# A change to a kernel

A Trainium2 kernel in Tile. Each change is traced through the code before it is run; then its result is given, and at the end why.

## The inputs

From the reference program:

~~~python
D_MODEL = 1024
BATCH = 1
SEQ = 128
DEPTH = 1
DEC_BATCH = 1
DEC_SEQ = 256
PAST_LEN = 128
GRID_W = 64
N_DIR = 2
N_BRANCH = 3
N_ADA = 9
D_FF = 2816
CONV_K = 3
EPS = 1e-6
S5_WIDTH = 512
S5_GROUP = 16
S5_GROUPS = S5_WIDTH // S5_GROUP
S5_STATE = 64
SSD_WIDTH = 512
SSD_HEADDIM = 64
SSD_HEADS = SSD_WIDTH // SSD_HEADDIM
SSD_GROUPS = 2
SSD_STATE = 64
SSD_CHUNK = 128
SSD_CONV_DIM = SSD_WIDTH + 2 * SSD_GROUPS * SSD_STATE
DN_HEADS = 4
DN_DK = 128
DN_DV = 128
DN_QK = DN_HEADS * DN_DK
DN_V = DN_HEADS * DN_DV
DN_CHUNK = 64
DN_CONV_DIM = 2 * DN_QK + DN_V
IN_SEGMENTS = (S5_WIDTH, SSD_WIDTH, SSD_CONV_DIM, N_DIR * SSD_HEADS, DN_CONV_DIM, N_DIR * DN_HEADS, N_DIR * DN_HEADS, DN_V, N_BRANCH * D_MODEL)
IN_WIDTH = sum(IN_SEGMENTS)
IN_SPLITS = tuple(int(s) for s in np.cumsum(IN_SEGMENTS)[:-1])
kernel_name = 'hybrid_s5_ssd_deltanet_diffusion_step'
~~~

The reference program's inputs, by name, type and shape:

~~~text
x_prompt: float32 [1, 128, 1024]
x_sample: float32 [1, 256, 1024]
state_s5_re: float32 [1, 1, 2, 32, 64]
state_s5_im: float32 [1, 1, 2, 32, 64]
state_ssd: float32 [1, 1, 2, 8, 64, 64]
state_dn: float32 [1, 1, 2, 4, 128, 128]
c: float32 [1, 1024]
c_ctx: float32 [1024]
ada_w: float32 [1, 1024, 9216]
ada_b: float32 [1, 9216]
norm_g: float32 [1, 3, 1024]
ffn_wi: float32 [1, 2, 1024, 5632]
ffn_wo: float32 [1, 2, 2816, 1024]
w_in: float32 [1, 1024, 6944]
s5_lam_re: float32 [1, 2, 32, 64]
s5_lam_im: float32 [1, 2, 32, 64]
s5_log_dt: float32 [1, 2, 32]
s5_b_re: float32 [1, 2, 32, 64, 16]
s5_b_im: float32 [1, 2, 32, 64, 16]
s5_c_re: float32 [1, 2, 32, 16, 64]
s5_c_im: float32 [1, 2, 32, 16, 64]
s5_d: float32 [1, 512]
s5_glu: float32 [1, 2, 512, 1024]
ssd_conv_w: float32 [1, 3, 768]
ssd_conv_b: float32 [1, 768]
ssd_dt_bias: float32 [1, 2, 8]
ssd_a_log: float32 [1, 2, 8]
ssd_d: float32 [1, 8]
ssd_norm_g: float32 [1, 512]
ssd_w_out: float32 [1, 512, 1024]
dn_conv_w: float32 [1, 3, 1536]
dn_dt_bias: float32 [1, 2, 4]
dn_a_log: float32 [1, 2, 4]
dn_norm_g: float32 [1, 128]
dn_w_out: float32 [1, 512, 1024]
w_out: float32 [1, 1024, 1024]
final_norm_g: float32 [1024]
~~~

## The kernel

This version passes the check below. Parts that the changes do not touch are left out, as marked.

~~~python
from contextlib import ExitStack
import numpy as np
import concourse.bass as bass
import concourse.tile as tile
from concourse import mybir
from concourse._compat import with_exitstack
from concourse.masks import make_identity
F32 = mybir.dt.float32
FR = mybir.dt.float32r
I32 = mybir.dt.int32
BF16 = mybir.dt.bfloat16
AF = mybir.ActivationFunctionType
ALU = mybir.AluOpType
AX = mybir.AxisListType
PSUM = bass.MemoryType.PSUM
DRAM = bass.MemoryType.DRAM
P = 128
D = 1024
KD = 8
T = 384
TC = 128
DFF = 2816
NF = 22
NH = 11
EPS = 1e-6
# ... lines 26 to 29 left out
RAWB = 3
HLB = 2
NW4 = 3
NSG = 2
NPM = 2
GK = ()
NSC = 0
NEARLY = (0, 0, 2, 1, 2)
NYF = 3
ROOT = True
# ... lines 40 to 42 left out
NPS = 2
NPC = 1
CHPS = "BCBA"
NAR = 6
VSEC = (2, 3, 4, 8)
TSEC = (5, 6, 7)
TW = T + 2
HALVES = ((0, 0, TC), (1, TC, T))
SMALL_SHAPES = {
# ... lines 52 to 55 left out
SMALL = list(SMALL_SHAPES)
NFIRST = 3
def pack(inp):
# ... lines 59 to 66 left out
    rows = aw[:, :, list(VSEC)]
# ... lines 68 to 87 left out
    def two(s, d):
        r = np.concatenate([s[0, 0], d[0, 0], s[0, 1], d[0, 1]])
        return c(np.broadcast_to(r, (P, 24)))
# ... lines 91 to 107 left out
    o["dmask"] = c(np.tile(np.eye(32, 16, dtype=np.float32), (4, 1)))
# ... lines 109 to 120 left out
    o["id64"] = c(np.tile(np.eye(64, dtype=np.float32), (2, 1)))
    o["eye16"] = c(np.broadcast_to(np.eye(16, dtype=np.float32).reshape(256), (P, 256)))
    small = [o.pop(n).reshape(P, -1) for n in SMALL]
# ... lines 124 to 127 left out
def tile_hybrid(ctx: ExitStack, tc: tile.TileContext, a, o):
    nc = tc.nc
    V, S, G, PE = nc.vector, nc.scalar, nc.gpsimd, nc.tensor
    const = ctx.enter_context(tc.tile_pool(name="const", bufs=1))
    wst = ctx.enter_context(tc.tile_pool(name="wst", bufs=1))
    tmp = ctx.enter_context(tc.tile_pool(name="tmp", bufs=2))
    small = ctx.enter_context(tc.tile_pool(name="small", bufs=2))
    b6 = ctx.enter_context(tc.tile_pool(name="b6", bufs=NB6))
    psd = ctx.enter_context(tc.tile_pool(name="psd", bufs=3, space=PSUM))
    psm = ctx.enter_context(tc.tile_pool(name="psm", bufs=3, space=PSUM))
    def psD(shape):
        return psd.tile(shape, F32, name="ps_d", tag="ps_d")
    def psA(shape):
        return psm.tile(shape, F32, name="ps_m", tag="ps_m", bufs=NPM)
    def psB(shape):
        return psm.tile(shape, F32, name="ps_s", tag="ps_s", bufs=NPS)
    def psC(shape):
        return psm.tile(shape, F32, name="ps_c", tag="ps_c", bufs=NPC)
    ident = const.tile([P, P], F32, name="ident")
    make_identity(nc, ident)
    ones = const.tile([P, P], F32, name="ones")
    G.memset(ones, 1.0)
    acc = small.tile([P, T], F32, name="acc", tag="acc", bufs=1)
    xv = [t[:, q] for t in (b6.tile([P, 4, T], F32, name="x1", tag="b6") for _ in range(2)) for q in range(4)]
    for m in range(KD):
        nc.sync.dma_start(out=xv[m], in_=a["x"][:, m, :])
    sv, smalls = {}, []
    for q, names in enumerate((SMALL[:NFIRST], SMALL[NFIRST:])):
        t = const.tile([P, sum(int(np.prod(SMALL_SHAPES[n])) for n in names)], F32, name=f"smalls{q}")
        smalls.append(t)
        at = 0
# ... lines 159 to 170 left out
    c32 = const.tile([P, KD, 32], F32, name="c32")
    G.memset(c32, 0.0)
    S.activation(c32[:, :, 0:2], cond, AF.Silu)
    mod = const.tile([P, 72, 2], F32, name="mod")
    def big(nm, shape=(3, 512)):
        t = b6.tile([P, 4 * TW], F32, name=nm, tag="b6")[:, 0:1536]
        if len(shape) == 2:
            return t.rearrange("p (a b) -> p a b", b=shape[1])
        return t.rearrange("p (a b c) -> p a b c", b=shape[1], c=shape[2])
    def blocks(nm, n, dt=F32):
        out = []
        while len(out) < n:
            t = b6.tile([P, 4, T], dt, name=nm, tag="b6")
            out += [t[:, q] for q in range(min(4, n - len(out)))]
        return out
    def ada_first(ap, n):
        pt = psm.tile([P, 512], F32, name="ps_m", tag="ps_m", bufs=NPM)
        for q in range(4):
            raw = ap.tile([P, 2, 512], F32, name="araw1", tag="araw", bufs=NAR)
# ... lines 190 to 195 left out
        rows = ap.tile([P, 512], F32, name="arows", tag="arows", bufs=1)
        S.copy(rows, pt)
        pt2 = psm.tile([P, 4, 4, 32], F32, name="ps_m", tag="ps_m", bufs=NPM)
        for b in range(4):
            PE.transpose(pt2[:, b].rearrange("p g r -> p (g r)"), rows[:, b * P:b * P + P], ident)
        t = small.tile([P, 2, 2, 2], F32, name="at", tag="at")
# ... lines 202 to 206 left out
    def ada_cols(s, rowp):
        for n in range(4):
            pt = psD([P, 256])
            for h in range(2):
                raw = wst.tile([P, 4, 256], F32, name="wraw", tag="wraw", bufs=RAWB)
# ... lines 212 to 221 left out
            t = small.tile([P, 2, 2], F32, name="at3", tag="at3")
# ... lines 223 to 226 left out
    def ada_rest(ap, secs, after=None, bufs=NAR):
        cb = ap.tile([P, 2, D], F32, name="cb")
# ... lines 229 to 232 left out
        for s in secs:
            t = small.tile([P, KD, 2], F32, name="at2", tag="at2")
            for b in range(KD):
                raw = ap.tile([P, D], F32, name="araw", tag="araw", bufs=bufs)
                nc.sync.dma_start(out=raw, in_=a["ada2"][VSEC.index(s), b])
                for e in range(2):
                    junk = ap.tile([P, D], BF16, name="ajunk", tag="ajunk", bufs=1)
# ... lines 240 to 243 left out
    def msec(s):
        return mod[:, 8 * s:8 * s + 8, :]
    def split_w(dram, nk, w=P, into=None):
        raw = wst.tile([P, nk, w], F32, name="wraw", tag="wraw", bufs=RAWB)
        nc.sync.dma_start(out=raw, in_=dram)
        hi, lo = into or (wst.tile([P, nk, w], FR, name=n, tag=n, bufs=HLB) for n in ("whi", "wlo"))
        S.copy(hi, raw)
        V.tensor_tensor(lo, raw, hi.bitcast(F32), op=ALU.subtract)
        return hi, lo
    def mm3(pt, w, xh, xl, k0, nk, start, stop):
        hi, lo = w
        for k in range(nk):
            PE.matmul(pt, hi[:, k, :], xh[k0 + k], start=start and k == 0, stop=False)
            PE.matmul(pt, hi[:, k, :], xl[k0 + k], start=False, stop=False)
            PE.matmul(pt, lo[:, k, :], xh[k0 + k], start=False, stop=stop and k == nk - 1)
    def rsqrt(y, x, root=False):
        t = small.tile(list(x.shape), F32, name="rsq", tag=f"rsq{x.shape[-1]}_{len(x.shape)}")
# ... lines 261 to 266 left out
        h = small.tile(list(x.shape), F32, name="rsh", tag=f"rsh{x.shape[-1]}_{len(x.shape)}")
        V.tensor_scalar(h, x, -0.5, None, op0=ALU.mult)
        for _ in range(1 if root else 3):
# ... lines 270 to 272 left out
    def sq_add(acc, xv, m):
        if m == 0:
            S.activation(acc, xv[0], AF.Square)
            return
        s = tmp.tile([P, T], F32, name="sq", tag="t384", bufs=NT3)
        S.activation(s, xv[m], AF.Square)
        V.tensor_tensor(acc, acc, s, op=ALU.add)
    def rstd_bcast(acc, width, copy=True, ps=None, rest=(), root=False):
# ... lines 281 to 285 left out
        r = small.tile([P, 3], F32, name="rs", tag="rs")
        V.tensor_scalar(r, st, 1.0 / width, EPS, op0=ALU.mult, op1=ALU.add)
        y = small.tile([P, 3], F32, name="ry", tag="ry")
# ... lines 289 to 294 left out
        rb = small.tile([P, T], F32, name="rb", tag="rb", bufs=1)
        S.copy(rb, pb)
        return rb
    def mod_scale(n, ks=slice(0, KD), r=None):
        r = small.tile([P, KD, 2], F32, name="mscale", tag="mscale") if r is None else r
        V.scalar_tensor_tensor(r[:, ks], msec(3 * n + 1)[:, ks], 1.0,
                               ng[:, n, ks].unsqueeze(2).to_broadcast([P, ks.stop - ks.start, 2]),
                               op0=ALU.add, op1=ALU.mult)
        return r
    def scaled(n):
        sc, sh = mod_scale(n), msec(3 * n)
        parts = [[b6.tile([P, 4, TW], FR, name=nm, tag="b6") for _ in range(2)] for nm in ("xh", "xl")]
# ... lines 307 to 309 left out
        xh, xl = ([t[k // 4][:, k % 4] for k in range(KD)] for t in parts)
        def step(xv, k):
            for e, s0, s1 in HALVES:
                S.activation(xh[k][:, s0:s1], xv[k][:, s0:s1], AF.Identity, scale=sc[:, k, e:e + 1])
                V.scalar_tensor_tensor(xl[k][:, s0:s1], xv[k][:, s0:s1], sc[:, k, e:e + 1],
                                       xh[k][:, s0:s1].bitcast(F32), op0=ALU.mult, op1=ALU.subtract)
        return xh, xl, sc, step
    def modnorm(rb, sc, xv, n, sections=None):
        hh, hl = blocks("hh", KD, FR), blocks("hl", KD, FR)
        sh = msec(3 * n)
        for k in range(KD):
# ... lines 321 to 323 left out
            t = tmp.tile([P, T], F32, name="nt", tag="t384", bufs=NT3)
# ... lines 325 to 332 left out
    def shifts(pt):
        t = small.tile([P, 2], F32, name="shc", tag="shc", bufs=4)
        V.tensor_copy(t, pt[:, T:TW])
        return t
    def ffn(f, xv, hh, hl, fill, rb=None, done=None, early=(), fill2=None):
        early = list(early)
        tw = T if rb is None else TW
        for part in range(2):
            gh, gl = blocks("gh", NH, FR), blocks("gl", NH, FR)
            for j in range(NH):
# ... lines 343 to 347 left out
                sa = tmp.tile([P, T], F32, name="sa", tag="t384", bufs=NT3)
                g = tmp.tile([P, T], F32, name="g", tag="t384", bufs=NT3)
# ... lines 350 to 366 left out
            if part == 0:
                gate = small.tile([P, KD, 2], F32, name="gate", tag="gate")
                V.tensor_scalar(gate, msec(2 if f == 0 else 8), 0.5, None, op0=ALU.mult)
            for m in range(KD):
                py = psd.tile([P, T], F32, name="ps_d", tag="ps_d")
# ... lines 372 to 380 left out
                if part == 1:
                    if m == 0:
                        acc = small.tile([P, T], F32, name="acc", tag="acc", bufs=1)
# ... lines 384 to 388 left out
    dram = ctx.enter_context(tc.tile_pool(name="dram", bufs=1, space=DRAM))
    dX = dram.tile([KD, P, T], F32, name="dX")
    dS = dram.tile([8, P, 2, 4, P], F32, name="dS")
    dE = dram.tile([8, P, 2, 2, 2, P], F32, name="dE")
    dK = dram.tile([4, 2, 4, 32, 240], F32, name="dK")
    dU = dram.tile([512, 8, 48], F32, name="dU")
    dL = dram.tile([2, 3, 4, P, 64], F32, name="dL")
    dI = dram.tile([2, 2, 3, 4, P, 64], F32, name="dI")
    dM = dram.tile([KD, 3, P, T], F32, name="dM")
    dZ = dram.tile([3, P, 512], F32, name="dZ")
    mu = const.tile([P, 2, 2, 32], F32, name="mu")
    def cmul(eng, out_r, out_i, xr, xi, yr, yi, t1, t2, neg_i=False):
        eng.tensor_tensor(out_r, xr, yr, op=ALU.mult)
        eng.tensor_tensor(t1, xi, yi, op=ALU.mult)
        eng.tensor_tensor(out_r, out_r, t1, op=ALU.subtract)
        eng.tensor_tensor(out_i, xr, yi, op=ALU.mult)
        eng.tensor_tensor(t2, xi, yr, op=ALU.mult)
        if neg_i:
            eng.scalar_tensor_tensor(out_i, out_i, -1.0, t2, op0=ALU.mult, op1=ALU.subtract)
        else:
            eng.tensor_tensor(out_i, out_i, t2, op=ALU.add)
    def s5_params(sp, after):
        lre, lim = sv["s5lam_re"], sv["s5lam_im"]
        n = [0]
        def t32():
            n[0] += 1
            return sp.tile([P, 32], F32, name=f"s5t{n[0]}")
        dt, mag, th, nn, rr, ab, sn, cs = (t32() for _ in range(8))
        S.activation(dt, sv["s5dt"], AF.Exp)
        V.tensor_tensor(mag, lre, dt, op=ALU.mult)
        S.activation(mag, mag, AF.Exp)
        V.tensor_tensor(th, lim, dt, op=ALU.mult)
        big = 12582912.0
# ... lines 422 to 435 left out
        pw = sp.tile([P, 2, 10, 32], F32, name="pw")
# ... lines 437 to 440 left out
        ta = sp.tile([P, 4, 32], F32, name="pwa")
        tb = sp.tile([P, 4, 32], F32, name="pwb")
# ... lines 443 to 447 left out
        V.tensor_scalar(mu[:, 1, 0], pw[:, 1, 8], -1.0, None, op0=ALU.mult)
        V.tensor_copy(mu[:, 1, 1], pw[:, 0, 8])
        den, t1, t2, cr, ci, lm = (t32() for _ in range(6))
        V.tensor_tensor(den, lre, lre, op=ALU.mult)
        V.tensor_tensor(t1, lim, lim, op=ALU.mult)
        V.tensor_tensor(den, den, t1, op=ALU.add)
# ... lines 454 to 456 left out
        V.tensor_tensor(cr, lm, lre, op=ALU.mult)
        V.tensor_tensor(t1, li, lim, op=ALU.mult)
        V.tensor_tensor(cr, cr, t1, op=ALU.add)
        V.tensor_tensor(cr, cr, den, op=ALU.mult)
        V.tensor_tensor(ci, li, lre, op=ALU.mult)
        V.tensor_tensor(t2, lm, lim, op=ALU.mult)
        V.tensor_tensor(ci, ci, t2, op=ALU.subtract)
        V.tensor_tensor(ci, ci, den, op=ALU.mult)
        bb = sp.tile([P, 2, 32, 32], F32, name="bb")
        G.memset(bb, 0.0)
        braw = sp.tile([P, 2, 32, 16], F32, name="braw")
        V.tensor_copy(braw[:, 0, 0, 0:1], after[:, 0:1])
        nc.sync.dma_start(out=braw, in_=a["s5b"])
        craw = sp.tile([P, 2, 32, 16], F32, name="craw")
        V.tensor_copy(craw[:, 0, 0, 0:1], after[:, 0:1])
        nc.sync.dma_start(out=craw, in_=a["s5c"])
        b12 = sp.tile([P, 1280], F32, name="tt", tag="tt")
# ... lines 474 to 476 left out
        pq = sp.tile([P, 2, 10, 32], F32, name="pq")
        pb = sp.tile([P, 2, 8, 32], F32, name="pb")
# ... lines 479 to 483 left out
    def s5_tables(sp, b, bb, craw, pq, pb):
        g0 = 4 * b
        gs = slice(g0, g0 + 4)
        E = sp.tile([P, 2, 4, 10, 16], F32, name="tE", bufs=1)
        B = sp.tile([P, 2, 4, 8, 16], F32, name="tB", bufs=1)
        def pv(t, ri, n):
            return t[:, ri, :, gs].rearrange("p k g -> p g k").unsqueeze(3).to_broadcast([P, 4, n, 16])
        def cv(t, ri, n):
            return t[:, ri, gs, 0:16].unsqueeze(2).to_broadcast([P, 4, n, 16])
        def outer(dst, co, pq, n):
            t = sp.tile([P, 1280], F32, name="tt", tag="tt")[:, 0:128 * n].rearrange("p (r g k i) -> p r g k i", r=2, g=4, i=16)
            for ri in range(2):
                V.tensor_tensor(dst[:, ri], cv(co, 0, n), pv(pq, ri, n), op=ALU.mult)
                V.tensor_tensor(t[:, ri], cv(co, 1, n), pv(pq, ri, n), op=ALU.mult)
            V.tensor_tensor(dst[:, 0], dst[:, 0], t[:, 1], op=ALU.subtract)
            return t
        t = outer(E, craw, pq, 10)
        V.scalar_tensor_tensor(E[:, 1], E[:, 1], -1.0, t[:, 0], op0=ALU.mult, op1=ALU.subtract)
        for j in range(2):
            for ri in range(2):
                nc.sync.dma_start(out=dE[2 * (b % 4) + j, :, b // 4, ri],
                                  in_=E[:, ri, 2 * j:2 * j + 2, 1:9, :].rearrange("p g k o -> p g (k o)"))
        yield
        t = outer(B, bb, pb, 8)
        V.tensor_tensor(B[:, 1], B[:, 1], t[:, 0], op=ALU.add)
        st = sp.tile([P, 2, 4, P], F32, name="tS", bufs=1)
        for ri in range(2):
            pt = psm.tile([P, 4, P], F32, name="ps_m", tag="ps_m", bufs=NPM)
            for g in range(4):
                PE.transpose(pt[:, g], B[:, ri, g].rearrange("p s i -> p (s i)"), ident)
            S.copy(st[:, ri], pt)
        nc.sync.dma_start(out=dS[b], in_=st)
        pf = psm.tile([P, P], F32, name="ps_m", tag="ps_m", bufs=NPM)
        pr = psm.tile([P, P], F32, name="ps_m", tag="ps_m", bufs=NPM)
        for ri in range(2):
            for g in range(4):
                for pt, r0, k0 in ((pf, 0, 0), (pr, 64, 2)):
                    PE.matmul(pt[32 * g:32 * g + 32, :], bb[r0:r0 + 64, ri, g0 + g, :],
                              E[r0:r0 + 64, ri, g, k0:k0 + 8, :].rearrange("p k o -> p (k o)"),
                              start=ri == 0, stop=ri == 1, tile_position=(r0, 32 * g))
        kc = sp.tile([P, 240], F32, name="tK", bufs=2)
        S.copy(kc[:, 0:128], pr)
        V.tensor_tensor(kc[:, 112:128], kc[:, 112:128], pf[:, 0:16], op=ALU.add)
        V.scalar_tensor_tensor(kc[:, 112:128], sv["dmask"], sv["s5d"][:, b:b + 1], kc[:, 112:128],
                               op0=ALU.mult, op1=ALU.add)
        S.copy(kc[:, 128:240], pf[:, 16:128])
        nc.sync.dma_start(out=dK[b % 4, b // 4].rearrange("g i c -> (g i) c"), in_=kc)
        yield
    tri, lev, id64 = sv["tri"], sv["lev"], sv["id64"]
    LE, GE, GT, LT = (tri[:, n, :] for n in range(4))
    INCL, STRICT = (LE, GE), (GT, LT)
    def dense_in(blk, hh, hl, tw=T, ps=psD):
        pt = ps([P, tw])
        mm3(pt, split_w(a["win"][blk], KD), hh, hl, 0, KD, True, True)
        return pt
    def unscaled(dst, pt, rb):
        n = dst.shape[0]
        V.tensor_tensor(dst, pt[0:n, 0:T], rb[0:n], op=ALU.mult)
        b = shifts(pt)
        for e, s0, s1 in HALVES:
            S.activation(dst[:, s0:s1], dst[:, s0:s1], AF.Identity, bias=b[0:n, e:e + 1])
    def scalars(mp, xh, xl, rb):
        pt = psB([P, TW])
        mm3(pt, split_w(a["wsm"], KD), xh, xl, 0, KD, True, True)
        row = mp.tile([32, T], F32, name="smrow")
        unscaled(row, pt, rb)
        p2 = psm.tile([P, 3, 32], F32, name="ps_m", tag="ps_m", bufs=NPM)
        for x in range(3):
            PE.transpose(p2[:, x, :], row[:, x * P:x * P + P], ident[0:32, 0:32])
        z, e, r, z2, p, da = (mp.tile([P, 3, 24], F32, name=f"sm{n}") for n in "zerypd")
        V.tensor_tensor(z, p2[:, :, 0:24], sv["dtb"].unsqueeze(1).to_broadcast([P, 3, 24]), op=ALU.add)
        V.scalar_tensor_tensor(e, z, -1.0, z, op0=ALU.mult, op1=ALU.min)
        S.activation(e, e, AF.Exp)
        beta = mp.tile([P, 3, 8], F32, name="beta")
        S.activation(beta, p2[:, :, 24:32], AF.Exp, scale=-1.0)
        nal = mp.tile([P, 24], F32, name="nal")
        S.activation(nal, sv["alog"], AF.Exp)
        V.tensor_scalar(beta, beta, 1.0, None, op0=ALU.add)
        V.reciprocal(beta, beta)
        V.tensor_scalar(r, e, 2.0, None, op0=ALU.add)
        V.reciprocal(r, r)
        V.tensor_tensor(e, e, r, op=ALU.mult)
        V.tensor_tensor(z2, e, e, op=ALU.mult)
# ... lines 567 to 569 left out
        V.scalar_tensor_tensor(p, p, 1.0, e, op0=ALU.add, op1=ALU.mult)
        V.tensor_scalar(z, z, 0.0, None, op0=ALU.max)
        sp = mp.tile([P, 3, 24], F32, name="spl")
        V.scalar_tensor_tensor(sp, p, 2.0, z, op0=ALU.mult, op1=ALU.add)
        V.scalar_tensor_tensor(da, sp, -1.0, nal.unsqueeze(1).to_broadcast([P, 3, 24]), op0=ALU.mult, op1=ALU.mult)
        pe = psm.tile([P, 3, 2, 3, 12], F32, name="ps_m", tag="ps_m", bufs=NPM)
        for d in range(2):
            dd = da[:, :, 12 * d:12 * d + 12]
            for kind, m in enumerate((INCL[d], STRICT[d], ones)):
                PE.matmul(pe[:, kind, d], m, dd, start=True, stop=True)
        E = mp.tile([P, 3, 2, 3, 12], F32, name="Eexp")
        S.activation(E.rearrange("p a b c d -> p (a b c d)"), pe.rearrange("p a b c d -> p (a b c d)"), AF.Exp)
        return sp, da, beta, E
    def conv(wk, t2, pt, blk, bias, dst=None, rb=None):
        w = sv["cw"][:, blk, :]
        ur = t2("ur", None)[:, 0:T]
        if rb is None:
            S.copy(ur, pt)
        else:
            unscaled(ur, pt, rb)
        cv = wk.tile([P, T], F32, name="cv", tag="sgate", bufs=NSG)
        V.tensor_scalar(cv, ur, w[:, 1:2], None, op0=ALU.mult)
        lat_i = ur[:, TC:T].rearrange("p (r c) -> p r c", c=64)
        lat_o = cv[:, TC:T].rearrange("p (r c) -> p r c", c=64)
        for tap, (o0, o1, i0, i1) in ((0, (1, None, 0, -1)), (2, (0, -1, 1, None))):
            ws = w[:, tap:tap + 1]
            oc, ic = cv[:, 0:TC][:, o0:o1], ur[:, 0:TC][:, i0:i1]
            V.scalar_tensor_tensor(oc, ic, ws, oc, op0=ALU.mult, op1=ALU.add)
            ol, il = lat_o[:, :, o0:o1], lat_i[:, :, i0:i1]
            V.scalar_tensor_tensor(ol, il, ws, ol, op0=ALU.mult, op1=ALU.add)
        dst = cv if dst is None else dst
        S.activation(dst, cv, AF.Silu, bias=bias if bias is not None else 0.0)
        return dst
    def transposes(srcs, ps=None):
        pt = ps([P, len(srcs), P]) if ps else psm.tile([P, len(srcs), P], F32, name="ps_m", tag="ps_m", bufs=NPM)
        for n, s in enumerate(srcs):
            PE.transpose(pt[:, n, :], s, ident)
        return pt
    def bc(v, shape, axis):
        return v.unsqueeze(axis).to_broadcast(shape)
    def mixer(es, xv, acc, xh, xl, sc):
        mp = es.enter_context(tc.tile_pool(name="mp", bufs=1))
        wk = es.enter_context(tc.tile_pool(name="wk", bufs=1))
        def t2(nm, shape=(4, P), dt=F32):
            t = wk.tile([P, 512], dt, name=nm, tag="t2", bufs=NT2)
            return t if shape is None else t.rearrange("p (a b) -> p a b", b=shape[1])
        def t1(nm):
            return wk.tile([P, 4, 64], F32, name=nm, tag="t1", bufs=NT1)
        def t3(nm, dt=F32):
            return tmp.tile([P, T], dt, name=nm, tag="t384", bufs=NT3)
        def w4(nm):
            return wk.tile([P, 2, 4, P], F32, name=nm, tag="w4", bufs=NW4)
        def weave(*gens):
            live = list(gens)
            while live:
                for g in list(live):
                    if next(g, live) is live:
                        live.remove(g)
        def chain(*gens):
            for g in gens:
                yield from g
        def beside(*gens):
            live = list(gens)
            while live:
                for g in list(live):
                    if next(g, live) is live:
                        live.remove(g)
                    else:
                        yield
        X3 = [slice(x * P, x * P + P) for x in range(3)]
        H2 = [slice(0, 64), slice(64, P)]
        pts = [dense_in(m, xh, xl, TW) for m in range(2)]
        rb = rstd_bcast(acc, D)
        for m in range(4):
            pt = pts[m] if m < 2 else dense_in(m, xh, xl, TW, psD if m < 3 else psC)
            ur = t2("ur", None)[:, 0:T]
            V.tensor_tensor(ur, pt[:, 0:T], rb, op=ALU.mult)
            bu = shifts(pt)
            us = wk.tile([P, 8, 48], F32, name="us", tag="sgate", bufs=NSG)
            for e, s0, s1 in HALVES:
                S.activation(us[:, :, s0 // 8:s1 // 8], ur[:, s0:s1].rearrange("p (c s) -> p s c", s=8),
                             AF.Identity, bias=bu[:, e:e + 1])
            nc.sync.dma_start(out=dU[m * P:m * P + P], in_=us)
        hh, hl = modnorm(rb, sc, xv, 1)
        sp, da, beta, E = scalars(mp, xh, xl, rb)
        E1, E2, E3 = (E[:, n] for n in range(3))
        strict = mp.tile([P, 2, P], FR, name="strict")
        S.copy(strict, tri[:, 2:4])
        dahl = mp.tile([P, 2, 3, 24], F32, name="dahl")
        V.tensor_copy(dahl[:, 0].bitcast(FR), da)
        V.tensor_tensor(dahl[:, 1], da, dahl[:, 0], op=ALU.subtract)
        UU = big("UU", (32, 48))
        du = dU.rearrange("(g i) s c -> s i g c", i=16)
        for s in range(8):
            nc.sync.dma_start(out=UU[16 * s:16 * s + 16], in_=du[s])
        Ss = [big("Ss", (2, 16, 48)) for q in range(2)]
        def chunk_inputs(b):
            sw = w4("sw")
            nc.sync.dma_start(out=sw, in_=dS[b])
            pt = psB([P, 2, 4, 48])
            for ri in range(2):
                for g in range(4):
                    PE.matmul(pt[:, ri, g], sw[:, ri, g], UU[:, 4 * b + g], start=True, stop=True)
            dst = Ss[b // 4][:, :, 4 * (b % 4):4 * (b % 4) + 4]
            S.copy(dst[0:64], pt[0:64])
            S.copy(dst[64:128, :, :, 0:16], pt[64:128, :, :, 15::-1])
            S.copy(dst[64:128, :, :, 16:48], pt[64:128, :, :, 47:15:-1])
        ktok, vtok = big("ktok", (3, 4, P)), big("vtok", (3, 4, P))
        qtok = big("qtok", (3, 4, P))
        ss = mp.tile([P, 2, 3, 4], F32, name="ssqk")
        for which, tokt in ((1, ktok), (0, qtok), (2, vtok)):
            for m in range(4):
                if which == 1 and m < NSC:
                    raw = conv(wk, t2, dense_in(10 + 4 * which + m, xh, xl, TW, psB), 6 + 4 * which + m, None, rb=rb)
                else:
                    raw = conv(wk, t2, dense_in(10 + 4 * which + m, hh, hl), 6 + 4 * which + m, None)
                pt = transposes([raw[:, X3[x]] for x in range(3)])
                S.copy(tokt[:, :, m], pt)
                if which < 2:
                    sq = raw
                    S.activation(sq, pt.rearrange("p a b -> p (a b)"), AF.Square)
                    V.tensor_reduce(ss[:, which, :, m], sq.rearrange("p (a b) -> p a b", b=P), axis=AX.X, op=ALU.add)
                if which == 0:
                    chunk_inputs(2 * m)
                    chunk_inputs(2 * m + 1)
        V.tensor_scalar(ss, ss, EPS, None, op0=ALU.add)
        rq = mp.tile([P, 2, 3, 4], F32, name="rqk")
        rsqrt(rq.rearrange("p a b c -> p (a b c)"), ss.rearrange("p a b c -> p (a b c)"))
        V.tensor_scalar(rq[:, 0], rq[:, 0], float(128.0 ** -0.5), None, op0=ALU.mult)
        qT, kT = big("qT", (4, T)), big("kT", (4, T))
        for which, tokt, dst in ((1, ktok, kT), (0, qtok, qT)):
            for x in range(3):
                eng = V if which else G
                eng.tensor_tensor(tokt[:, x], tokt[:, x], bc(rq[:, which, x], [P, 4, P], 2), op=ALU.mult)
                pt = transposes([tokt[:, x, m] for m in range(4)])
                S.copy(dst[:, :, X3[x]], pt)
        for j in range(31):
            x0 = j if j in range(1, 16) else 16 + j
            nx = 2 if 0 < j < 16 else 1
            cur = slice(x0, x0 + 17, 16) if nx == 2 else slice(x0, x0 + 1)
            prv = slice(x0 - 1, x0 + 16, 16) if nx == 2 else slice(x0 - 1, x0)
            for q, eng in enumerate((V, G)):
                gs = slice(16 * q, 16 * q + 16)
                t = [wk.tile([P, 2, 2, 16], F32, name=f"sc{q}{w}", tag=f"sc{q}{w}", bufs=2) for w in range(2)]
                for w in range(2):
                    hv = sv["s5h"][:, w:w + 1, gs] if j == 0 else Ss[q][:, w, :, prv].rearrange("p g x -> p x g")
                    eng.tensor_tensor(t[w][:, 0:nx], bc(mu[:, w, :, gs], [P, nx, 2, 16], 1),
                                      bc(hv, [P, nx, 2, 16], 2), op=ALU.mult)
                eng.tensor_tensor(t[0][:, 0:nx], t[0][:, 0:nx], t[1][:, 0:nx], op=ALU.add)
                sv_ = Ss[q][:, :, :, cur].rearrange("p r g x -> p x r g")
                eng.tensor_tensor(sv_, sv_, t[0][:, 0:nx], op=ALU.add)
        hfin = mp.tile([P, 2, 32], F32, name="hfin")
        for q in range(2):
            S.copy(hfin[:, :, 16 * q:16 * q + 16], Ss[q][:, :, :, 15])
        nc.sync.dma_start(out=o["s5"], in_=hfin)
        xtok = mp.tile([P, 3, 8, 64], F32, name="xtok")
        for m in range(4):
            raw = conv(wk, t2, dense_in(4 + m, hh, hl), m, sv["cb"][:, m:m + 1])
            pt = transposes([raw[:, X3[x]] for x in range(3)])
            S.copy(xtok.rearrange("p x h c -> p x (h c)")[:, :, m * P:m * P + P], pt)
        bT, cT = mp.tile([P, T], F32, name="bT"), mp.tile([P, T], F32, name="cT")
        conv(wk, t2, dense_in(8, hh, hl), 4, sv["cb"][:, 4:5], bT)
        conv(wk, t2, dense_in(9, hh, hl), 5, sv["cb"][:, 5:6], cT)
        btok = mp.tile([P, 3, P], F32, name="btok")
        S.copy(btok, transposes([bT[:, X3[x]] for x in range(3)]))
        def segments(x, c0, ps):
            pt = ps([P, 4, P])
            for d in range(2):
                for w in range(2):
                    A = t2("Atri", dt=FR)
                    G.tensor_tensor(A, bc(INCL[d], [P, 4, P], 1), bc(dahl[:, w, x, 12 * d + c0:12 * d + c0 + 4], [P, 4, P], 2),
                                    op=ALU.mult)
                    PE.matmul(pt.rearrange("p h i -> p (h i)"), strict[:, d], A.rearrange("p h i -> p (h i)"),
                              start=d + w == 0, stop=d + w == 2)
            s_ = t2("seg")
            S.activation(s_, pt, AF.Exp)
            return s_
        def silu2(pt, dst):
            th = wk.tile([P, T], F32, name="th", tag="sgate", bufs=NSG)[:, 0:dst.shape[-1]]
            S.activation(th, pt, AF.Tanh, scale=0.5)
            V.scalar_tensor_tensor(dst, th, 1.0, pt, op0=ALU.add, op1=ALU.mult)
        for n in range(2):
            pp = [psd.tile([P, 256], F32, name="ps_d", tag="ps_d") for _ in range(3)]
            for half in range(2):
                hi, lo = split_w(a["wz"][n, half], 4, w=256)
                for x in range(3):
                    for k in range(4):
                        kk = 4 * half + k
                        PE.matmul(pp[x], hh[kk][:, X3[x]], hi[:, k], start=kk == 0, stop=False)
                        PE.matmul(pp[x], hl[kk][:, X3[x]], hi[:, k], start=False, stop=False)
                        PE.matmul(pp[x], hh[kk][:, X3[x]], lo[:, k], start=False, stop=kk == 7)
            for x in range(3):
                zt = wk.tile([P, 256], F32, name="zt", tag="sgate", bufs=NSG)
                silu2(pp[x], zt)
                nc.sync.dma_start(out=dZ[x, :, 256 * n:256 * n + 256], in_=zt)
        hdn = wk.tile([P, 8, P], F32, name="hdn")
        nc.sync.dma_start(out=hdn, in_=a["hdn"])
        aT, Lc, Lo = {}, {}, {}
        nbt = mp.tile([P, 3, 8], F32, name="nbt")
        V.tensor_scalar(nbt, beta, -1.0, None, op0=ALU.mult)
        for x in range(3):
            sgb = []
            aT2 = wk.tile([P, 2, 4, P], F32, name="aT", tag="aT", bufs=3)
            aT[x, 0], aT[x, 1] = aT2[:, 0], aT2[:, 1]
            both = segments(x, 8, psA)
            for d in range(2):
                sb = t2("segb")
                G.tensor_tensor(sb, both, bc(nbt[:, x, 4 * d:4 * d + 4], [P, 4, P], 2), op=ALU.mult)
                seg = t2("segd") if d == 0 else both
                G.tensor_tensor(seg, both, bc(INCL[d], [P, 4, P], 1), op=ALU.mult)
                sgb.append((seg, sb))
                Lc[x, d] = t1("Lc")
                Lo[x, d] = wk.tile([P, 4, 64], F32, name="Lo", tag="Lo", bufs=6)
            for hp in range(2):
                hs = slice(2 * hp, 2 * hp + 2)
                pt = psA([P, 2, 2, P])
                for h in range(2):
# ... lines 787 to 789 left out
                for d in range(2):
                    seg, sb = sgb[d]
                    ro, co = (H2[0], H2[1]) if d == 0 else (H2[1], H2[0])
                    V.tensor_tensor(aT[x, d][:, hs], pt[:, :, 1], seg[:, hs], op=ALU.mult)
                    for r_ in H2:
                        V.tensor_tensor(Lc[x, d][r_, hs], pt[r_, :, 0, r_], sb[r_, hs, r_], op=ALU.mult)
                    V.tensor_tensor(Lo[x, d][ro, hs], pt[ro, :, 0, co], sb[ro, hs, co], op=ALU.mult)
            for d in range(2):
                nc.sync.dma_start(out=dL[d, x].rearrange("h p c -> p h c"), in_=Lc[x, d])
        def blk(t, d, b4):
            v = t[d].rearrange("x h (b r) c -> (x h b) r c", b=2)
            return v[:, 16 * b4:16 * b4 + 16, 16 * b4:16 * b4 + 16]
        def inv16(d):
            U = t1("U16").rearrange("p a (b c) -> p (a b) c", c=16)[0:96]
            W = t1("W16").rearrange("p a (b c) -> p (a b) c", c=16)[0:96]
            V.tensor_copy(W, sv["eye16"][0:96].rearrange("p (a b) -> p a b", b=16))
            for b4 in range(4):
                nc.sync.dma_start(out=U[24 * b4:24 * b4 + 24], in_=blk(dL, d, b4))
            for j in range(14, -1, -1) if d == 0 else range(1, 16):
                c = slice(j + 1, 16) if d == 0 else slice(0, j)
                n = c.stop - c.start
                t = t1("T16").rearrange("p a (b c) -> p (a b) c", c=16)[0:96]
                V.tensor_tensor(t[:, 0:n, 0:n], bc(U[:, j, c], [96, n, n], 1),
                                W[:, c, c].rearrange("p k c -> p c k"), op=ALU.mult)
                V.tensor_reduce(W[:, j, c], t[:, 0:n, 0:n], axis=AX.X, op=ALU.add)
                yield
            WT = t1("W16").rearrange("p a (b c) -> p (a b) c", c=16)[0:96]
            G.tensor_copy(WT, W.rearrange("p a b -> p b a"))
            for n, w in enumerate((W, WT)):
                for b4 in range(4):
                    nc.sync.dma_start(out=blk(dI[n], d, b4), in_=w[24 * b4:24 * b4 + 24])
        Hc = []
        for q in range(2):
            hc = big("Hc", (2, 16, 48))
            S.copy(hc[0:64, :, :, 1:48], Ss[q][0:64, :, :, 0:47])
            S.copy(hc[64:128, :, :, 0:15], Ss[q][64:128, :, :, 14::-1])
            S.copy(hc[64:128, :, :, 16:47], Ss[q][64:128, :, :, 46:15:-1])
            h0 = sv["s5h"][:, :, 16 * q:16 * q + 16]
            for r_, z0, i0 in ((H2[0], 0, 16), (H2[1], 15, 47)):
                G.memset(hc[r_, :, :, z0:z0 + 1], 0.0)
                G.tensor_copy(hc[r_, :, :, i0], h0[r_])
            Hc.append(hc)
        gsh, gsl = blocks("gsh", 4, FR), blocks("gsl", 4, FR)
        dk = dK.rearrange("b q g i c -> b i (q g) c")
        for j in range(8):
            ew = w4("ew").rearrange("p q (r g) c -> p q r g c", r=2)
            nc.sync.dma_start(out=ew, in_=dE[j])
            if j % 2 == 0:
                tw = w4("tw")
                for s in range(8):
                    nc.sync.dma_start(out=tw[16 * s:16 * s + 16].rearrange("p q g c -> p (q g) c"),
                                      in_=dk[j // 2, 0:16, :, 16 * (7 - s):16 * (7 - s) + P])
                pt = psB([P, 4, P])
            for g in range(2):
                G4 = 2 * j + g
                for n in range(3):
                    for q in range(2):
                        lh = UU[:, 16 * q + G4] if n == 0 else Hc[q][:, n - 1, G4]
                        rh = tw[:, q, 2 * (j % 2) + g] if n == 0 else ew[:, q, n - 1, g]
                        PE.matmul(pt[64 * q:64 * q + 48, 2 * (j % 2) + g], lh, rh, start=n == 0, stop=n == 2)
            if j % 4 == 0:
                ysb = b6.tile([P, 8, 8, 16], F32, name="ysb", tag="b6")
                G.memset(ysb, 0.0)
            if j % 2 == 1:
                for q in range(2):
                    r_ = slice(64 * q, 64 * q + 48)
                    S.copy(ysb[r_, :, 2 * (j - 1) % 8:2 * (j - 1) % 8 + 4].rearrange("p t g o -> p g t o"),
                           pt[r_].rearrange("p g (t o) -> p g t o", o=16))
            if j % 4 == 3:
                gt = [t3("gt") for _ in range(2)]
# ... lines 860 to 868 left out
        def gate(n, m):
            s_ = wk.tile([P, T], F32, name="sgate", tag="sgate", bufs=NSG)
            S.activation(s_, dense_in(22 + KD * n + m, hh, hl), AF.Tanh, scale=0.5)
            return s_
        def br(n, m, xh, xl):
            pt = psd.tile([P, T], F32, name="ps_d", tag="ps_d")
            mm3(pt, split_w(a["wbr"][m, n], 4), xh, xl, 0, 4, True, True)
            return pt
        def gates():
            cols = chain(*(ada_cols(s, lambda: wk.tile([P, 256], F32, name="arow")) for s in TSEC))
            for n in (2, 1):
                for m in range(KD):
                    nc.sync.dma_start(out=dM[m, n], in_=gate(n, m))
                    next(cols, None)
                    yield
            for m in range(KD):
                next(cols, None)
                sg = gate(0, m)
                yield
                s_ = wk.tile([P, T], F32, name="sgate", tag="sgate", bufs=NSG)
                S.activation(s_, br(1, m, gsh, gsl), AF.Tanh, scale=0.5)
                G.tensor_scalar(s_, s_, 0.5, 0.5, op0=ALU.mult, op1=ALU.add)
                V.scalar_tensor_tensor(sg, sg, 1.0, s_, op0=ALU.add, op1=ALU.mult)
# ... lines 892 to 895 left out
        def every(n, g, steps):
            for _ in range(steps):
                next(g)
                yield from (None,) * n
        dense = gates()
        weave(inv16(0), inv16(1), every(3, dense, 5))
        def mm64(dst, lh, rh):
            for h in range(4):
                for r_ in H2:
                    PE.matmul(dst[r_, h], lh[r_, h], rh[r_, h] if len(rh.shape) == 3 else rh[r_], start=True, stop=True)
        def inverse(x, d, ps):
            ro, co = (H2[0], H2[1]) if d == 0 else (H2[1], H2[0])
# ... lines 908 to 912 left out
            YF = wk.tile([P, 4, P], F32, name="YF", tag="YF", bufs=NYF)
            G.memset(YF, 0.0)
            Y = t1("Y")
            nc.sync.dma_start(out=Y, in_=dI[0, d, x].rearrange("h p c -> p h c"))
            X = t1("X16")
            nc.sync.dma_start(out=X, in_=dI[1, d, x].rearrange("h p c -> p h c"))
            for lvl in range(2):
# ... lines 920 to 927 left out
                XN = t1("X16")
                V.tensor_tensor(XN, X, pd[:, 0], op=ALU.add)
                if lvl == 0:
                    YN = t1("YN")
                    V.tensor_tensor(YN, Y, pd[:, 1], op=ALU.add)
                    Y = YN
                else:
                    for r_ in H2:
                        V.tensor_tensor(YF[r_, :, r_], Y[r_], pd[r_, 1], op=ALU.add)
                X = XN
                yield
# ... lines 939 to 949 left out
            return YF
        oacc = big("oacc", (3, 4, P))
        YFs = {}
        def inverses(ps, *units):
            for x, d in units:
                YFs[x, d] = yield from inverse(x, d, ps)
        def dn_unit(x, d, first, lat, update, ps):
# ... lines 957 to 959 left out
            YF = YFs[x, d]
            r = vtok[:, x]
            Sd = hdn[:, 4 * d:4 * d + 4]
            if lat:
# ... lines 964 to 966 left out
                r = t2("rt")
                V.tensor_tensor(r, pk, bc(E1[:, d, x, 8:12], [P, 4, P], 2), op=ALU.mult)
                V.tensor_tensor(r, vtok[:, x], r, op=ALU.subtract)
                yield
# ... lines 971 to 973 left out
                qs = t2("qs")
                V.tensor_tensor(qs, pq_, bc(E1[:, d, x, 8:12], [P, 4, P], 2), op=ALU.mult)
                if not first:
                    G.tensor_tensor(oacc[:, x], oacc[:, x], qs, op=ALU.add)
# ... lines 978 to 1023 left out
        def ssd_intra(x, ps):
            py = ps([P, 8, 64])
            for g in range(2):
                W = [t2("Wdt") for _ in range(2)]
                for d in range(2):
                    gm = wk.tile([P, P], F32, name="gm", tag="gm", bufs=2)
# ... lines 1030 to 1041 left out
        def ssd_state(x, d, lat, update, ps):
# ... lines 1043 to 1049 left out
            if update:
                de = small.tile([P, 8], F32, name="de", tag="de")
# ... lines 1052 to 1068 left out
        def dn_out(x, ps):
# ... lines 1070 to 1072 left out
            so = small.tile([P, 4], F32, name="so", tag="so")
            V.tensor_reduce(so, sq, axis=AX.X, op=ALU.add)
            V.tensor_scalar(so, so, 1.0 / 128, EPS, op0=ALU.mult, op1=ALU.add)
            sr = small.tile([P, 4], F32, name="sr", tag="sr")
# ... lines 1077 to 1082 left out
        def ssd_out(x, ps):
# ... lines 1084 to 1088 left out
            so = small.tile([P, 1], F32, name="so1", tag="so1")
            S.activation(sq, y, AF.Square, accum_out=so)
            V.tensor_scalar(so, so, 0.25 / 512, EPS, op0=ALU.mult, op1=ALU.add)
            sr = small.tile([P, 1], F32, name="sr1", tag="sr1")
# ... lines 1093 to 1109 left out
        def reload(n, m):
            t = t2("re", None)[:, 0:T]
            nc.sync.dma_start(out=t, in_=dM[m, n])
            return t
# ... lines 1114 to 1132 left out
        hdng = mp.tile([P, 1], F32, name="hdng")
# ... lines 1134 to 1147 left out
        acc = small.tile([P, T], F32, name="acc", tag="acc", bufs=1)
        gate2 = small.tile([P, KD, 2], F32, name="gate", tag="gate")
        V.tensor_scalar(gate2, msec(5), 0.5, None, op0=ALU.mult)
# ... lines 1151 to 1153 left out
        for m in range(KD):
            xo = t3("xo")
            nc.sync.dma_start(out=xo, in_=dX[m])
            py = psd.tile([P, T], F32, name="ps_d", tag="ps_d")
# ... lines 1158 to 1164 left out
    with tc.tile_pool(name="s5p", bufs=1) as s5pool:
        for m in range(KD):
            sq_add(acc, xv, m)
        rb = rstd_bcast(acc, D, ps=psB)
        ada_first(s5pool, 0)
        early = []
        def weights(n):
            for _ in range(n):
                n = len(early)
                into = [b6.tile([P, KD, P], FR, name=nm, tag="b6") for nm in ("whi", "wlo")] if n > 1 else None
                early.append(split_w(a["wi"][0, n // 2, n % 2], KD, into=into))
        def sections(n):
            weights(NEARLY[n])
            if n > 0:
                ada_first(s5pool, n)
        hh, hl = modnorm(rb, small.tile([P, KD, 2], F32, name="mscale", tag="mscale"), xv, 0, sections)
        nc.sync.dma_start(out=smalls[1], in_=a["small1"])
        weights(NEARLY[4])
        zr = s5pool.tile([P, 256], F32, name="zr")
# ... lines 1184 to 1187 left out
        def all_tables():
            for b in range(8):
                yield from s5_tables(s5pool, b, *tabs)
        tables = all_tables()
        def fill(m, g):
            if m < 8 or 11 <= m < 19:
                next(rest, None)
            if m not in (0, 5, 9, 11, 16, 20):
                next(tables, None)
        def fill2(part, m):
            if part == 0:
                next(rest, None)
        parts = []
        def done(xv, m, _):
            if m == 0:
                parts.extend(scaled(1))
            nc.sync.dma_start(out=dX[m], in_=xv[m])
            parts[3](xv, m)
# ... lines 1206 to 1208 left out
    warm, sqs = small.tile([P, 1], F32, name="warm"), []
    def done(xv, m, acc):
        if m == 0:
            S.activation(warm, acc[:, 0:1], AF.Sqrt)
        elif m == KD - 1:
            sqs.append(tmp.tile([P, T], F32, name="sq", tag="t384", bufs=NT3))
            S.activation(sqs[0], xv[m], AF.Square)
    with tc.tile_pool(name="lastp", bufs=1) as lastp:
        last = []
        def fill(m, g):
            if m == 0:
                last.append(ada_rest(lastp, (8,), g, 3))
            else:
                next(last[0], None)
# ... lines 1223 to 1227 left out
OUTS = {"y": (P, KD, T), "s5": (P, 2, 32), "ssd": (P, 2, 256), "dn": (P, 8, P)}
def kernel(**inputs):
# ... lines 1230 to 1233 left out
    a = {n: nc.dram_tensor(f"in_{n}_dram", v.shape, mybir.dt.from_np(v.dtype), kind="ExternalInput").ap()
         for n, v in arrays.items()}
    o = {n: nc.dram_tensor(f"out_{n}_dram", s, F32, kind="ExternalOutput").ap() for n, s in OUTS.items()}
# ... lines 1237 to 1247 left out
~~~

## The check

Each version is built for the chip and then run in the instruction-level simulator with its race detector on. The run must end, and the outputs must be finite and agree with the reference within bounds. A version can fail by a data race, a semaphore race, a deadlock, NaN or inf, wrong values, a read of memory that it has not written, or a refusal by the build. The simulator fills memory that was never written with NaN and refuses most reads of bytes that still belong to an earlier tile. Tile gives a tile its slot at its first write; tiles of one tag take their slots in the order in which the code first writes them, while other ready work may be reordered; a deadlock over slots is found when the kernel is built.

## Change 1, to the kernel above

~~~diff
--- before.py
+++ after.py
@@ -580,23 +580,24 @@
         E = mp.tile([P, 3, 2, 3, 12], F32, name="Eexp")
         S.activation(E.rearrange("p a b c d -> p (a b c d)"), pe.rearrange("p a b c d -> p (a b c d)"), AF.Exp)
         return sp, da, beta, E
-    def conv(wk, t2, pt, blk, bias, dst=None, rb=None):
+    def conv(wk, ur, pt, blk, bias, dst=None, rb=None):
         w = sv["cw"][:, blk, :]
-        ur = t2("ur", None)[:, 0:T]
+        rows = lambda v: v.rearrange("p (r c) -> p r c", c=64)
+        mid = ur[:, :, 1:65]
+        cv = wk.tile([P, T], F32, name="cv", tag="sgate", bufs=NSG)
         if rb is None:
-            S.copy(ur, pt)
+            S.copy(mid, rows(pt))
+            S.activation(cv, pt, AF.Identity, scale=w[:, 1:2])
         else:
-            unscaled(ur, pt, rb)
-        cv = wk.tile([P, T], F32, name="cv", tag="sgate", bufs=NSG)
-        V.tensor_scalar(cv, ur, w[:, 1:2], None, op0=ALU.mult)
-        lat_i = ur[:, TC:T].rearrange("p (r c) -> p r c", c=64)
-        lat_o = cv[:, TC:T].rearrange("p (r c) -> p r c", c=64)
-        for tap, (o0, o1, i0, i1) in ((0, (1, None, 0, -1)), (2, (0, -1, 1, None))):
-            ws = w[:, tap:tap + 1]
-            oc, ic = cv[:, 0:TC][:, o0:o1], ur[:, 0:TC][:, i0:i1]
-            V.scalar_tensor_tensor(oc, ic, ws, oc, op0=ALU.mult, op1=ALU.add)
-            ol, il = lat_o[:, :, o0:o1], lat_i[:, :, i0:i1]
-            V.scalar_tensor_tensor(ol, il, ws, ol, op0=ALU.mult, op1=ALU.add)
+            V.tensor_tensor(mid, rows(pt[:, 0:T]), rows(rb), op=ALU.mult)
+            b = shifts(pt)
+            for e, r0, r1 in ((0, 0, 2), (1, 2, 6)):
+                S.activation(mid[:, r0:r1], mid[:, r0:r1], AF.Identity, bias=b[:, e:e + 1])
+            S.activation(rows(cv), mid, AF.Identity, scale=w[:, 1:2])
+        S.copy(ur[:, 0, 65:66], ur[:, 1, 1:2])
+        S.copy(ur[:, 1, 0:1], ur[:, 0, 64:65])
+        for tap in (0, 2):
+            V.scalar_tensor_tensor(rows(cv), ur[:, :, tap:tap + 64], w[:, tap:tap + 1], rows(cv), op0=ALU.mult, op1=ALU.add)
         dst = cv if dst is None else dst
         S.activation(dst, cv, AF.Silu, bias=bias if bias is not None else 0.0)
         return dst
@@ -636,6 +637,11 @@
                         live.remove(g)
                     else:
                         yield
+        pads = [mp.tile([P, 6, 66], F32, name=f"ur{n}") for n in range(2)]
+        for t in pads:
+            for c in (0, 65):
+                V.memset(t[:, :, c:c + 1], 0.0)
+        urs = (pads[n % 2] for n in range(18))
         X3 = [slice(x * P, x * P + P) for x in range(3)]
         H2 = [slice(0, 64), slice(64, P)]
         pts = [dense_in(m, xh, xl, TW) for m in range(2)]
@@ -662,7 +668,7 @@
         du = dU.rearrange("(g i) s c -> s i g c", i=16)
         for s in range(8):
             nc.sync.dma_start(out=UU[16 * s:16 * s + 16], in_=du[s])
-        Ss = [big("Ss", (2, 16, 48)) for q in range(2)]
+        Ss = [big("Ss", (32, 48)) for ri in range(2)]
         def chunk_inputs(b):
             sw = w4("sw")
             nc.sync.dma_start(out=sw, in_=dS[b])
@@ -670,19 +676,20 @@
             for ri in range(2):
                 for g in range(4):
                     PE.matmul(pt[:, ri, g], sw[:, ri, g], UU[:, 4 * b + g], start=True, stop=True)
-            dst = Ss[b // 4][:, :, 4 * (b % 4):4 * (b % 4) + 4]
-            S.copy(dst[0:64], pt[0:64])
-            S.copy(dst[64:128, :, :, 0:16], pt[64:128, :, :, 15::-1])
-            S.copy(dst[64:128, :, :, 16:48], pt[64:128, :, :, 47:15:-1])
+            for ri in range(2):
+                dst = Ss[ri][:, 4 * b:4 * b + 4]
+                S.copy(dst[0:64], pt[0:64, ri])
+                S.copy(dst[64:128, :, 0:16], pt[64:128, ri, :, 15::-1])
+                S.copy(dst[64:128, :, 16:48], pt[64:128, ri, :, 47:15:-1])
         ktok, vtok = big("ktok", (3, 4, P)), big("vtok", (3, 4, P))
         qtok = big("qtok", (3, 4, P))
         ss = mp.tile([P, 2, 3, 4], F32, name="ssqk")
         for which, tokt in ((1, ktok), (0, qtok), (2, vtok)):
             for m in range(4):
                 if which == 1 and m < NSC:
-                    raw = conv(wk, t2, dense_in(10 + 4 * which + m, xh, xl, TW, psB), 6 + 4 * which + m, None, rb=rb)
+                    raw = conv(wk, next(urs), dense_in(10 + 4 * which + m, xh, xl, TW, psB), 6 + 4 * which + m, None, rb=rb)
                 else:
-                    raw = conv(wk, t2, dense_in(10 + 4 * which + m, hh, hl), 6 + 4 * which + m, None)
+                    raw = conv(wk, next(urs), dense_in(10 + 4 * which + m, hh, hl), 6 + 4 * which + m, None)
                 pt = transposes([raw[:, X3[x]] for x in range(3)])
                 S.copy(tokt[:, :, m], pt)
                 if which < 2:
@@ -708,28 +715,26 @@
             nx = 2 if 0 < j < 16 else 1
             cur = slice(x0, x0 + 17, 16) if nx == 2 else slice(x0, x0 + 1)
             prv = slice(x0 - 1, x0 + 16, 16) if nx == 2 else slice(x0 - 1, x0)
-            for q, eng in enumerate((V, G)):
-                gs = slice(16 * q, 16 * q + 16)
-                t = [wk.tile([P, 2, 2, 16], F32, name=f"sc{q}{w}", tag=f"sc{q}{w}", bufs=2) for w in range(2)]
-                for w in range(2):
-                    hv = sv["s5h"][:, w:w + 1, gs] if j == 0 else Ss[q][:, w, :, prv].rearrange("p g x -> p x g")
-                    eng.tensor_tensor(t[w][:, 0:nx], bc(mu[:, w, :, gs], [P, nx, 2, 16], 1),
-                                      bc(hv, [P, nx, 2, 16], 2), op=ALU.mult)
-                eng.tensor_tensor(t[0][:, 0:nx], t[0][:, 0:nx], t[1][:, 0:nx], op=ALU.add)
-                sv_ = Ss[q][:, :, :, cur].rearrange("p r g x -> p x r g")
-                eng.tensor_tensor(sv_, sv_, t[0][:, 0:nx], op=ALU.add)
+            t = [wk.tile([P, 2, 2, 32], F32, name=f"sc{w}", tag=f"sc{w}", bufs=2) for w in range(2)]
+            for w in range(2):
+                hv = sv["s5h"][:, w:w + 1, :] if j == 0 else Ss[w][:, :, prv].rearrange("p g x -> p x g")
+                V.tensor_tensor(t[w][:, 0:nx], bc(mu[:, w], [P, nx, 2, 32], 1), bc(hv, [P, nx, 2, 32], 2), op=ALU.mult)
+            V.tensor_tensor(t[0][:, 0:nx], t[0][:, 0:nx], t[1][:, 0:nx], op=ALU.add)
+            for ri in range(2):
+                sv_ = Ss[ri][:, :, cur].rearrange("p g x -> p x g")
+                V.tensor_tensor(sv_, sv_, t[0][:, 0:nx, ri], op=ALU.add)
         hfin = mp.tile([P, 2, 32], F32, name="hfin")
-        for q in range(2):
-            S.copy(hfin[:, :, 16 * q:16 * q + 16], Ss[q][:, :, :, 15])
+        for ri in range(2):
+            S.copy(hfin[:, ri], Ss[ri][:, :, 15])
         nc.sync.dma_start(out=o["s5"], in_=hfin)
         xtok = mp.tile([P, 3, 8, 64], F32, name="xtok")
         for m in range(4):
-            raw = conv(wk, t2, dense_in(4 + m, hh, hl), m, sv["cb"][:, m:m + 1])
+            raw = conv(wk, next(urs), dense_in(4 + m, hh, hl), m, sv["cb"][:, m:m + 1])
             pt = transposes([raw[:, X3[x]] for x in range(3)])
             S.copy(xtok.rearrange("p x h c -> p x (h c)")[:, :, m * P:m * P + P], pt)
         bT, cT = mp.tile([P, T], F32, name="bT"), mp.tile([P, T], F32, name="cT")
-        conv(wk, t2, dense_in(8, hh, hl), 4, sv["cb"][:, 4:5], bT)
-        conv(wk, t2, dense_in(9, hh, hl), 5, sv["cb"][:, 5:6], cT)
+        conv(wk, next(urs), dense_in(8, hh, hl), 4, sv["cb"][:, 4:5], bT)
+        conv(wk, next(urs), dense_in(9, hh, hl), 5, sv["cb"][:, 5:6], cT)
         btok = mp.tile([P, 3, P], F32, name="btok")
         S.copy(btok, transposes([bT[:, X3[x]] for x in range(3)]))
         def segments(x, c0, ps):
@@ -819,15 +824,16 @@
                 for b4 in range(4):
                     nc.sync.dma_start(out=blk(dI[n], d, b4), in_=w[24 * b4:24 * b4 + 24])
         Hc = []
-        for q in range(2):
-            hc = big("Hc", (2, 16, 48))
-            S.copy(hc[0:64, :, :, 1:48], Ss[q][0:64, :, :, 0:47])
-            S.copy(hc[64:128, :, :, 0:15], Ss[q][64:128, :, :, 14::-1])
-            S.copy(hc[64:128, :, :, 16:47], Ss[q][64:128, :, :, 46:15:-1])
-            h0 = sv["s5h"][:, :, 16 * q:16 * q + 16]
+        for ri in range(2):
+            hc = big("Hc", (32, 48))
+            h0 = sv["s5h"][:, ri]
             for r_, z0, i0 in ((H2[0], 0, 16), (H2[1], 15, 47)):
-                G.memset(hc[r_, :, :, z0:z0 + 1], 0.0)
-                G.tensor_copy(hc[r_, :, :, i0], h0[r_])
+                S.activation(hc[r_, :, z0], ones[r_, 0:32], AF.Copy, scale=0.0)
+                S.copy(hc[r_, :, i0], h0[r_])
+            S.copy(hc[0:64, :, 1:16], Ss[ri][0:64, :, 0:15])
+            S.copy(hc[0:64, :, 17:48], Ss[ri][0:64, :, 16:47])
+            S.copy(hc[64:128, :, 0:15], Ss[ri][64:128, :, 14::-1])
+            S.copy(hc[64:128, :, 16:47], Ss[ri][64:128, :, 46:15:-1])
             Hc.append(hc)
         gsh, gsl = blocks("gsh", 4, FR), blocks("gsl", 4, FR)
         dk = dK.rearrange("b q g i c -> b i (q g) c")
@@ -844,7 +850,7 @@
                 G4 = 2 * j + g
                 for n in range(3):
                     for q in range(2):
-                        lh = UU[:, 16 * q + G4] if n == 0 else Hc[q][:, n - 1, G4]
+                        lh = UU[:, 16 * q + G4] if n == 0 else Hc[n - 1][:, 16 * q + G4]
                         rh = tw[:, q, 2 * (j % 2) + g] if n == 0 else ew[:, q, n - 1, g]
                         PE.matmul(pt[64 * q:64 * q + 48, 2 * (j % 2) + g], lh, rh, start=n == 0, stop=n == 2)
             if j % 4 == 0:
~~~

### Trace

1. Hunks in order.
 a. `conv` takes a padded `ur` [P,6,66] instead of a `t2` tile. The centre tap moves to ScalarE, two halo copies are added, and each outer tap becomes one VectorE instruction; `cv` stays on tag `sgate`.
 b. `mixer` adds two `mp` tiles `ur0` and `ur1`, VectorE memsets of columns 0 and 65, and the generator `urs` of 18 items.
 c. `Ss` is split by real/imaginary part, shape (32,48), still two `b6` tiles.
 d. `chunk_inputs` writes `Ss[ri]`.
 e. The `conv` calls pass `next(urs)`.
 f. The scan runs on VectorE only, with tags `sc0` and `sc1`; `hfin` is re-indexed.
 g. `Hc` is split by `ri`, and its fills move from GpSimd to ScalarE.
 h. The matmul reads `Hc[n - 1][:, 16 * q + G4]`.

2. Is the padded convolution equal to the old one? `mid = ur[:, :, 1:65]` puts token 64r+c at row r, column c+1. Tap 0 reads columns 0..63, so output c sees token c-1; tap 2 reads columns 2..65, so output c sees c+1. Rows 0 and 1 are the 128 text tokens. `S.copy(ur[:, 0, 65:66], ur[:, 1, 1:2])` gives token 63 its right neighbour 64, and `S.copy(ur[:, 1, 0:1], ur[:, 0, 64:65])` gives token 64 its left neighbour 63. Row 0 column 0 and row 1 column 65 stay zero. Rows 2 to 5 are the four latent rows of 64, isolated by zeros as the old `lat_i`/`lat_o` slices made them. Skipping an edge and adding zero agree.

3. Are all bytes of `ur` written before the taps read them? The memsets cover columns 0 and 65 of all six rows of both tiles, and `S.copy(mid, rows(pt))` covers 1..64. On the third convolution, `pads[0]` again, the zero cells have not been overwritten: only (0,65) and (1,0) are rewritten, by the halo copies. No unwritten byte is read.

4. How many `next(urs)` are made? Three tensors of four blocks give 12, `xtok` gives 4, `bT` and `cT` give 2: 18, matching `range(18)`. No StopIteration arises. The `rb` branch needs `which == 1 and m < NSC`; with `NSC = 0` it never runs.

5. Ordering around `ur`: ScalarE writes `mid` and then reads part of it, VectorE reads it, and two convolutions later ScalarE rewrites the tile. These are all accesses to a Tile tile, so the RAW and the WAR get waits from the tracked accesses. Same-engine RAW on ScalarE is tracked as well, since dependencies are per tile rather than per engine. `cv` is written whole by ScalarE, then updated in place by two VectorE instructions with identical output and `in1` patterns, then read by Silu. No unordered pair is found.

6. Operand legality in `conv`: `S.activation(cv, pt, AF.Identity, scale=w[:, 1:2])` reads a [P,384] fp32 PSUM tile with a [P,1] scale, which the Trainium skill's ScalarE page allows as a per-partition pointer operand. The VectorE taps have two SBUF inputs, both starting at partition 0, so the different-quadrant hazard does not appear. The patterns have a partition and two free dims.

7. Slot order. `cv` remains the one `sgate` tile per convolution. Dropping the `t2` request removes demand only. In `b6`, the first-write order was ktok, qtok, `Ss[0]` (chunk 0), `Ss[1]` (chunk 4), vtok. Now `Ss[1]` is first written in chunk 0, still after qtok's first copy and before vtok. No other `b6` tile was first written between, so the sequence is the same. For `Hc`, tile 0 is filled from `Ss[0]` and then tile 1 from `Ss[1]`, as before, so the same slot is freed between the two. No new cycle appears.

8. `chunk_inputs`: `dst = Ss[ri][:, 4 * b:4 * b + 4]` is [P,4,48]; `pt[0:64, ri]` is [64,4,48]. The reversed slice 15::-1 has 16 elements and 47:15:-1 has 32, matching 0:16 and 16:48. For b=7, groups 28..31 are within 32.

9. Scan. `bc(mu[:, w], [P, nx, 2, 32], 1)` goes [P,2,32] to [P,nx,2,32]; `hv` is [P,nx,32] with axis 2 broadcast. At j=0: `x0`=16, nx=1, `hv` is s5h [P,1,32]. At j=1: cur is 1 and 17, prv is 0 and 16. At j=15: cur 15 and 31, prv 14 and 30. At j=30: cur 46, prv 45. The products use `Ss[0]` and `Ss[1]`, both read before the two final adds, so no part is updated before the other is used. `t[0][:, 0:nx, ri]` is [P,nx,32], as is `sv_`. The per-element arithmetic matches the old version; groups 0..31 are simply joined.

10. `hfin[:, ri]` receives `Ss[ri][:, :, 15]`, [P,32], the same bytes as the two half copies.

11. `Hc` coverage. Partitions 0..63: column 0 zero, 16 from h0, 1..15 from 0..14, 17..47 from 16..46. Partitions 64..127: 15 zero, 47 from h0, 0..14 from 14 down to 0, 16..46 from 46 down to 16. All 48 columns are written; the old order let h0 overwrite column 16, and the new ranges skip it. Could the zero come out NaN? The source `ones[r_, 0:32]` is memset to 1.0 at the start, so 1.0 times 0.0 is 0.0. This takes Copy as applying `scale`, as the ACTIVATE formula func(scale * in + bias) says; the Trainium skill gives Copy special operand handling without spelling it out, so a little doubt stays.

12. Matmul: `Hc[n - 1][:, 16 * q + G4]` is [P,48], with n-1 as the real/imaginary part. At j=7, g=1, q=1 the index is 31. `ew[:, q, n - 1, g]` is unchanged, so the parts pair up.

13. Space. The pads add 2·6·66·4 = 3168 bytes per partition in `mp`. The scan tiles were 8 of 256 B and are now 4 of 512 B: 2048 both times. `NB6`, `NT1`, `NT2` and `NT3` are in lines left out, so no total can be formed; about 3 KiB of growth could meet a tight allocation.

14. Left-out lines of `gates`, `dn_unit` and others could hold another user of `conv` or `Ss`; none is printed, and nothing is concluded from them.

15. Weighing: no printed line yields a fault. Residual risks are the 3168 bytes in `mp` and the Copy with scale 0.0. The riskiest new access is the halo read at columns 0 and 65, closed by `V.memset(t[:, :, c:c + 1], 0.0)` and the two halo copies. The forecast is that the version passes.

Verdict before the run: it passes the check (chance of passing: 84 in 100).

### Result

The version passed the check. It also gave the right result on a Trainium2 chip.

## Why change 1 passed

A near version deadlocked:

~~~text
DeadlockException: Deadlock detected!
Tile ur_3419 (needed by I-3422, InstMemset from kernel.py::643) is waiting for a slot of tag 'ur' (without tag= or offset=, a tile's tag is its name) of pool 'mp' (bufs=1); all of that tag's slots are held by ur_3418.
Tile YF_6530 (needed by I-6531, InstMemset from kernel.py::920) is waiting for a slot of tag 'YF' (without tag= or offset=, a tile's tag is its name) of pool 'wk' (bufs=3); all of that tag's slots are held by YF_5965, YF_5986, YF_6509.
[cut]
~~~

From that version to this one:

~~~diff
--- before.py
+++ after.py
@@ -638,5 +638,5 @@
                     else:
                         yield
-        pads = [mp.tile([P, 6, 66], F32, name="ur") for _ in range(2)]
+        pads = [mp.tile([P, 6, 66], F32, name=f"ur{n}") for n in range(2)]
         for t in pads:
             for c in (0, 65):
~~~

The change keeps two padded tiles alive at once. `pads[n % 2]` serves 18 convolutions, so tile 0 is used by convolutions 0, 2, ..., 16 and tile 1 by 1, 3, ..., 17. Neither can be released before its last use, and both are memset before the first convolution. Pool `mp` is opened with `bufs=1`, so each tag has one slot.

The line that keeps this right is `pads = [mp.tile([P, 6, 66], F32, name=f"ur{n}") for n in range(2)]`. A tile without `tag=` or `offset=` takes its name as tag, as the message states; `ur0` and `ur1` are therefore two tags with one slot each.

The near version differs only in `name="ur"` for both. Its message has `ur_3419`, needed by the memset I-3422, waiting for the one slot of tag 'ur', held by `ur_3418`. The holder is still needed by convolution 16, while convolution 1, earlier in the code, needs the tile that waits. Convolution 16 likely stands behind convolution 1 through shared `sgate` slots; the message does not print those links. The second entry, `YF_6530` waiting on three held `YF` slots, likely follows from that stall.

The convolution is unchanged in value: the memsets and the two halo copies supply each row's neighbours.

The trace in hindsight. The forecast was right, but the real slot risk was never tested. Step 1 names `ur0` and `ur1` and step 13 counts both tiles, yet no step asks how many slots `mp` gives them; step 7, on slot order, treats `sgate`, `t2`, `b6` and `Hc` only. Steps 2 to 4 decided the values soundly. False in step 1: "its fills move from GpSimd to ScalarE"; only the zero and h0 fills move, since the three state copies were already `S.copy`. The result settles step 13's doubt about 3168 bytes and step 11's about Copy with scale 0.0, the latter on the chip too. Steps 13 and 14 met left-out lines and said so.

To carry over. When a change adds several long-lived tiles, without a `bufs=` of their own, to a `bufs=1` pool and uses them in turn, check that each has its own name or tag, because a tile without `tag=` or `offset=` takes its name as tag and such same-named tiles share one slot.
